# A change to a kernel

A Trainium2 kernel in raw Bass. Each change is traced through the code before it is run; then its result is given, and at the end why.

## The inputs

From the reference program:

~~~python
D_MODEL = 1024
BATCH = 1
SEQ = 512
DEPTH = 1
D_MIX = 2 * D_MODEL
SSD_INNER = D_MIX // 2
SSD_HEAD_DIM = 64
SSD_HEADS = SSD_INNER // SSD_HEAD_DIM
SSD_GROUPS = 2
SSD_HEADS_PER_GROUP = SSD_HEADS // SSD_GROUPS
SSD_STATE = 128
CONV_WIDTH = 4
CONV_DIM = SSD_INNER + 2 * SSD_GROUPS * SSD_STATE
CHUNK = 128
POOL_WINDOWS = (2, 4, 8, 16)
POOL_WIDTH = D_MIX - SSD_INNER
POOL_GROUP_DIM = POOL_WIDTH // len(POOL_WINDOWS)
IN_PROJ_DIM = SSD_INNER + CONV_DIM + SSD_HEADS + POOL_WIDTH
MEM_LEN = 256
XATTN_HEADS = 4
XATTN_HEAD_DIM = D_MODEL // XATTN_HEADS
D_FF = int(math.ceil((8 * D_MODEL / 3) / 256) * 256)
EPS = 1e-6
DEPTH_2 = 2
CHUNK_2 = 64
Q_BLOCK = 128
N_MIXERS = 2
HEAD_DIM = 128
N_MEM = 256
MEM_HEADS = 4
MEM_WIDTH = MEM_HEADS * HEAD_DIM
MIX_WIDTH = 2 * D_MODEL
CONV_WIDTH_2 = MIX_WIDTH - MEM_WIDTH
CONV_KERNEL = 31
ATT_HEADS = (MIX_WIDTH - MEM_WIDTH) // HEAD_DIM
ATT_WIDTH = ATT_HEADS * HEAD_DIM
IDX_HEADS = 8
IDX_DIM = 64
TOPK_MAX = 256
NEG = -1e30
def setup_inputs(seed=0):
    out = dict(first_inputs(seed))
    for name, value in second_inputs(seed + 1).items():
        if name != "x":
            out[name + "_2"] = value
    return out
def setup_inputs(seed=0):
    import zlib
    import numpy as np
    out = dict(_drawn_inputs(seed))
    spreads = {}
    factors = {'conv_b': 2.897,
     'd_skip': 5.67,
     'ssd_norm': 4.102,
     'pool_scale': 4.26,
     'xattn_norm': 8.0,
     'mem_norm': 8.0,
     'ffn_norm': 3.824,
     'mem_2': 3.003,
     'mem_ln_g_2': 8.0,
     'mem_ln_b_2': 8.0,
     'a_conv_b_2': 8.0,
     'a_ln_g_2': 5.576,
     'a_ln_b_2': 8.0,
     'a_w_mkv_2': 3.614,
     'a_post_b_2': 4.059,
     'b_w_mkv_2': 4.921,
     'b_post_b_2': 5.681}
    for name, (base, spread) in spreads.items():
        noise = np.random.default_rng([zlib.crc32(name.encode()), seed]).standard_normal(out[name].shape)
        drawn = base * np.exp(spread * noise) if base else spread * noise
        out[name] = __import__('jax').numpy.asarray(drawn.astype(out[name].dtype))
    for name, factor in factors.items():
        out[name] = (out[name] * factor).astype(out[name].dtype)
    return out
~~~

## The kernel

This version passes the check below. Parts that the changes do not touch are left out, as marked.

~~~python
from contextlib import ExitStack
import numpy as np
import concourse.bass as bass
from concourse import mybir
ALU = mybir.AluOpType
ACT = mybir.ActivationFunctionType
AX = mybir.AxisListType
F32 = mybir.dt.float32
F32R = mybir.dt.float32r
P = 128
D = 1024
DT = D // P
T = 512
TT = T // P
MEM = 256
MT = MEM // P
KT = 8
WC = 256
EPS = 1e-6
LN_EPS = 1e-5
SSD_INNER = 1024
HEADS = 16
HD = 64
GROUPS = 2
HPG = HEADS // GROUPS
# ... lines 26 to 28 left out
XS = SSD_INNER // P
CHUNKS = T // P
WINDOWS = (2, 4, 8, 16)
PAD = 15
D_FF = 2816
XH_ = 4
Z0, XBC0, DT0, V0 = 0, 1024, 2560, 2576
# ... lines 36 to 49 left out
    at, n = {}, 0
    for name, size in sizes:
        at[name] = n
# ... lines 53 to 59 left out
JOBS, N_JOBS = plan(
    [("kv1_k", 4), ("kv1_v", 4), ("xbc", 6), ("dt", 1), ("v", 4), ("z", 4), ("pool", 1), ("wo_pool", 4),
     ("wo_ssd", 4), ("q1", 4), ("kva_k", 2), ("kva_v", 2), ("wo1", 4)]
    + [x for c, n in enumerate(FF_CHUNKS) for x in ((f"gu{c}", n), (f"down{c}", 4))]
    + [("kvb_k", 2), ("kvb_v", 2), ("a_glu", GLU_1), ("a_qm", 2), ("a_glu2", CT_ - GLU_1), ("a_gate", 8), ("a_out", 8),
       ("b_k", 1), ("b_v", 1), ("b_qi", 2), ("b_qm", 2), ("b_q", 6), ("b_gate", 8), ("b_out", 8)])
def mem_early_tasks(layer, n):
    return ([(f"mv{layer}_{n // 2 - 1}", 1)] if n >= 2 and n % 2 == 0 else []) + ([(f"mp{layer}_{n // 2}", 2)] if n % 2 else [])
def mem_late_tasks(layer, n):
    return [(f"ms{layer}_{n // 2}", 2)] if n < 8 and n % 2 == 0 else []
# ... lines 70 to 75 left out
def logit_banks(u):
    return 2 if UNITS[u][0] < 2 else 4
def slot_tasks(s):
    return [(f"bV{u}", 1) for u in units_of(s - 3)] + (mem_early_tasks(1, s + 1) if s < 8 else []) + \
# ... lines 80 to 89 stand in the diff
    + [t for n in range(9) for t in mem_early_tasks(0, n) + mem_late_tasks(0, n)] + [("a_mean", 1), ("a_var", 1), ("mean_a", 1), ("var_a", 1)]
    + [(f"idx{g}", 4) for g in range(5)] + mem_late_tasks(1, 0) + [t for n in range(N_SLOTS) for t in slot_tasks(n)]
    + [("mean_b", 1), ("var_b", 1), ("out", 8)])
def taps_after():
# ... lines 94 to 102 left out
BANK, BEFORE, CONV_BEFORE = [], [], []
# ... lines 104 to 131 left out
def program(nc, A, out):
    with ExitStack() as ctx:
        def sem(name):
            return ctx.enter_context(nc.semaphore(name))
# ... lines 136 to 138 left out
        def at(name, shape, offset, dt=F32):
            return nc.alloc_sbuf_tensor_at(name, shape, dt, offset=offset)
# ... lines 141 to 145 left out
        KB = 1024
# ... lines 147 to 150 left out
        rX = region(16 * KB)
        x_hi = at("x_hi", [P, DT, T], rX, F32R)
        x_lo = at("x_lo", [P, DT, T], region(16 * KB), F32R)
        rY = region(48 * KB)
        y_hi = at("y_hi", [P, 12, T], rY, F32R)
        y_lo = at("y_lo", [P, 12, T], rY + 24 * KB, F32R)
        rM = region(16 * KB)
# ... lines 158 to 168 left out
        tri = at("tri", [P, P], region(512))
# ... lines 170 to 178 left out
        mem1 = at("mem1", [P, MT, D], rS + 16 * KB)
# ... lines 180 to 184 left out
        xdt = at("xdt", [P, HEADS, HD], rS)
        xdd = at("xdd", [P, HEADS, HD], rS + 4 * KB)
        o = rS + 16 * ROW
        zs = at("zs", [P, TT, D], o)
        wbuf = at("wbuf", [P, 2, ROW], rM + 16 * KB - 8 * ROW)
        bT = at("bT", [P, GROUPS, T], o + 16 * KB)
        cT = at("cT", [P, GROUPS, T], o + 20 * KB)
        b_nat = at("b_nat", [P, CHUNKS, GROUPS * STATE], o + 24 * KB)
        cbm = at("cbm", [P, CHUNKS, GROUPS, P], o + 28 * KB)
        assert 16 * ROW + 32 * KB <= 41 * KB
# ... lines 195 to 200 stand in the diff
              enumerate(("dt_", "adt", "acs", "eacs", "dtd", "cdec"))]
        dt_, adt, acs, eacs, dtd, cdec = sm
# ... lines 203 to 208 stand in the diff
        pT = at("pT", [P, MT, XH_, T], rS + 16 * KB)
        pr = at("pr", [P, 2, XH_, MEM], rY + 16 * KB)
        mem2 = at("mem2", [P, MT, D], rY + 40 * KB)
        sst = at("sst", [P, TT, 4, XH_], rSm)
# ... lines 213 to 218 left out
        hc = at("hc", [P, CT_, HP + T], rY)
        ya_lo = at("ya_lo", [P, 8, T], rY + 26112, F32R)
        cacc = at("cacc", [P, T], rY + 26112 + 16 * KB)
        ya0_hi = at("ya0_hi", [P, 4, T], rS, F32R)
        sqa = [nring[:, 0, :], nring[:, 1, :]] + [at(f"sqa{i}", [P, T], rY + 26112 + 8 * KB + i * 2 * KB)[:] for i in range(4)]
# ... lines 224 to 282 left out
        w_used = sem("w_used")
        g_free = [sem("g_free0"), sem("g_free1")]
        t_ready = sem("t_ready")
        t_free = [sem(f"t_free{i}") for i in range(4)]
        const_ready = sem("const_ready")
        dve_chain, act_chain, pool_chain = sem("dve_chain"), sem("act_chain"), sem("pool_chain")
# ... lines 289 to 297 left out
        conv_ready, silu_ready = sem("conv_ready"), sem("silu_ready")
        xs_ready = sem("xs_ready")
        dtx, sp_e, sp_l, adt_ready = sem("dtx"), sem("sp_e"), sem("sp_l"), sem("adt_ready")
        ac_ready, ac_exp, small_ready = sem("ac_ready"), sem("ac_exp"), sem("small_ready")
        d_hi, d_lo, d_ready, pool_group = sem("d_hi"), sem("d_lo"), sem("d_ready"), sem("pool_group")
# ... lines 303 to 309 stand in the diff
        ys_hi, ys_lo = sem("ys_hi"), sem("ys_lo")
        h_done = sem("h_done")
        q_ready, mx_ready, e_ready, p_ready, pT_ready = sem("q_ready"), sem("mx_ready"), sem("e_ready"), sem("p_ready"), sem("pT_ready")
        o_hi, o_lo = sem("o_hi"), sem("o_lo")
        mem2_n, m2_hi, m2_lo, mvar = sem("mem2_n"), sem("m2_hi"), sem("m2_lo"), sem("mvar")
# ... lines 315 to 331 left out
        def w_cols(name, c0, k0=0):
            w = A[name][0]
            return lambda c: w[k0 * P:(k0 + KT) * P, bass.ds(c0 + c, WC)].rearrange("(k p) c -> p k c", p=P)
        block = ctx.enter_context(nc.Block())
        @block.sync
        def _(sp):
            def slot_free(j):
                sp.wait_ge(w_split, j - 1)
            def load(j, par, src, kt=KT, c=(0, WC)):
                h = kt // 2
                for a, b in ((0, h), (h, kt)):
                    sp.dma_start(w_raw[:, par, a:b, c[0]:c[1]], src[:, a:b, :]).then_inc(w_loaded[par], 16)
            def stream(base, n, src, step=WC):
                def one(j, par, c, wait=True):
                    if wait:
                        slot_free(j)
                    load(j, par, src(c))
                if base < 2 or n < 4:
                    for i in range(n):
                        one(base + i, (base + i) % 2, i * step, base + i >= 2)
                    return
                with sp.Fori(0, n // 2) as t:
                    for i in range(2):
                        one(t * 2 + (base + i), (base + i) % 2, t * (2 * step) + i * step)
                for i in range(n // 2 * 2, n):
                    one(base + i, (base + i) % 2, i * step)
            for s, rows in enumerate(PARAM_SETS):
                r = 0
                for name, arr, n in rows:
# ... lines 361 to 368 left out
                    sp.dma_start(p_rows[r:r + n, s, :], v).then_inc(in_small, 16)
                    r += n
            sp.dma_start(mem1[:], A["mem"][0].rearrange("(m p) d -> p m d", p=P)).then_inc(in_mem1, 16)
            sp.dma_start(x_nat[:], A["x"][0].rearrange("(m p) d -> p m d", p=P)).then_inc(in_x, 16)
            for i, n in enumerate(("dt_bias", "a_log", "d_skip")):
                sp.dma_start(bc[:, i, :], A[n][0].partition_broadcast(P)).then_inc(in_bc, 16)
            stream(JOBS["kv1_k"], 4, w_cols("w_kv", 0))
            stream(JOBS["kv1_v"], 4, w_cols("w_kv", D))
            stream(JOBS["xbc"], 6, w_cols("w_in", XBC0))
            j = JOBS["dt"]
# ... lines 379 to 389 stand in the diff
            stream(JOBS["wo_ssd"] + 2, 2, w_cols("w_out_mix", 2 * WC))
            stream(JOBS["q1"], 4, w_cols("w_q", 0))
            stream(JOBS["kva_k"], 2, w_cols("a_w_mkv_2", 0))
            stream(JOBS["kva_v"], 2, w_cols("a_w_mkv_2", MH_ * P))
            stream(JOBS["wo1"], 4, w_cols("w_o", 0))
            sp.wait_ge(kv_ready, 1)
            sp.wait_ge(t_ready, TASKS[f"s1_{TT - 1}"] + 2)
            sp.dma_start(k_m[0][:], k_t[:]).then_inc(kv_moved, 16)
            sp.dma_start(v_m[0][:], v_t[:]).then_inc(kv_moved, 16)
            f0 = 0
            for c, n in enumerate(FF_CHUNKS):
                gu = A["w_gate_up"][0].rearrange("(k p) c -> p k c", p=P)
                base = JOBS[f"gu{c}"]
                with sp.Fori(0, n // 2) as t:
                    for i in range(2):
                        par = (base + i) % 2
                        slot_free(t * 2 + (base + i))
                        for h in range(2):
                            src = gu[:, :, bass.ds(t * (2 * P) + (h * D_FF + (f0 + i) * P), P)]
                            sp.dma_start(w_raw[:, par, :, h * P:(h + 1) * P], src).then_inc(w_loaded[par], 16)
# ... lines 410 to 420 left out
            with sp.Fori(0, GLU_1 // 2) as t:
                for i in range(2):
                    par = (base + i) % 2
                    slot_free(t * 2 + (base + i))
                    for h in range(2):
                        sp.dma_start(w_raw[:, par, :, h * P:(h + 1) * P], aw[:, :, bass.ds(t * (2 * P) + (h * CW + i * P), P)]).then_inc(w_loaded[par], 16)
            stream(JOBS["a_qm"], 2, w_cols("a_w_in_2", 2 * CW))
            for i in range(GLU_1, CT_):
                j = JOBS["a_glu2"] + i - GLU_1
                slot_free(j)
                for h in range(2):
                    c = h * CW + i * P
                    sp.dma_start(w_raw[:, j % 2, :, h * P:(h + 1) * P], aw[:, :, c:c + P]).then_inc(w_loaded[j % 2], 16)
# ... lines 434 to 436 left out
            def out_halves(base, w):
                for i in range(4):
                    j = base + i
                    slot_free(j)
                    for h, r0 in enumerate((AH, 0)):
                        src = w[r0 * P:(r0 + 4) * P, i * WC:(i + 1) * WC].rearrange("(k p) c -> p k c", p=P)
                        sp.dma_start(w_raw[:, j % 2, 4 * h:4 * h + 4, :], src).then_inc(w_loaded[j % 2], 16)
# ... lines 444 to 449 left out
            for n, (c0, src, w) in enumerate(((0, int(o[1]), P), (P, int(o[4]), ID), (P + ID, int(o[4]), ID))):
                sp.dma_start(w_raw[:, j % 2, :, c0:c0 + w], bw[:, :, src:src + w]).then_inc(w_loaded[j % 2], 16)
            j = JOBS["b_v"]
            slot_free(j)
            for n, (c0, src, w) in enumerate(((0, int(o[2]), P), (P, int(o[5]), IH))):
                sp.dma_start(w_raw[:, j % 2, :, c0:c0 + w], bw[:, :, src:src + w]).then_inc(w_loaded[j % 2], 16)
# ... lines 456 to 462 left out
            for i in range(8):
                sp.wait_ge(on_ready, i + 1)
                m, h = i // 2, i % 2
                sp.dma_start(out[0, m * P:(m + 1) * P, h * T:(h + 1) * T], onat[:, i % 2, :]).then_inc(out_done[i % 2], 16)
            for done_sem in out_done:
                sp.wait_ge(done_sem, 16 * 4)
        @block.gpsimd
        def _(pool):
            pool_n = [0]
            def link(ins):
                pool_n[0] += 1
                ins.then_inc(pool_chain, 1)
                pool.wait_ge(pool_chain, pool_n[0])
# ... lines 476 to 491 left out
            def job(j, par, loads, used):
                pool.wait_ge(w_loaded[par], loads)
                if used is not None:
                    pool.wait_ge(w_used, used)
# ... lines 496 to 547 left out
        def _(pe):
# ... lines 549 to 562 left out
            def products_as_ready(j, hi, lo, wait, kt=KT, k0=0):
# ... lines 564 to 572 left out
                last.then_inc(w_used, 1)
# ... lines 574 to 581 left out
            def jobs(base, n, work):
                def one(j, par, free):
                    slot(j, par, free)
                    work(par).then_inc(w_used, 1)
# ... lines 586 to 595 left out
            def bank(i):
                if BEFORE[i]:
                    pe.wait_ge(t_free[BANK[i]], BEFORE[i])
                return t_bank[:, BANK[i], :]
            def statistic(i, n, src, base, used):
# ... lines 601 to 606 left out
                last.then_inc(t_ready, 1)
            def sq(k):
                return nring[:, k % 2, :]
            def squares_sum(i, nth, k0, k1):
                if k0 == 0:
                    bank(i)
                for k in range(k0, k1):
# ... lines 614 to 617 left out
                    else:
                        last.then_inc(t_ready, 1)
# ... lines 620 to 625 left out
            last.then_inc(t_ready, 1)
            b = bank(1)
            n = SET_ROWS[4]
            nc.tensor.transpose(b[:, 0:n], p_rows[0:n, 4, :], ident[0:n, 0:n]).then_inc(t_ready, 1)
            pe.wait_ge(mem1_n, MT)
            for i in range(4):
# ... lines 632 to 636 left out
                last.then_inc(t_ready, 1)
            pe.wait_ge(in_x, 16)
            for k in range(DT):
# ... lines 640 to 642 left out
                last.then_inc(t_ready, 1)
# ... lines 644 to 647 left out
            def xbc_T(i):
                pe.wait_ge(silu_ready, i + 1)
                b = bank(TASKS["xbcT"] + i)
                src = acc[:, i % 2, 0:T] if i < XS else bT[:, i - XS, :]
                for c in range(CHUNKS):
                    last = nc.tensor.transpose(b[:, c * P:(c + 1) * P], src[:, c * P:(c + 1) * P], ident[:])
                last.then_inc(t_ready, 1)
# ... lines 655 to 662 left out
            jobs(JOBS["dt"], 1, lambda par: products_nat(par, x_hi, x_lo, TT, n=HEADS))
            with_v = JOBS["v"]
            jobs(with_v, 2, lambda par: products_T(par, x_hi, x_lo))
            pe.wait_ge(adt_ready, 1)
# ... lines 667 to 681 stand in the diff
                b = bank(TASKS["cb"] + i)
                for q in range(4):
                    c, g = (4 * i + q) // GROUPS, q % GROUPS
# ... lines 685 to 691 stand in the diff
            for g in range(4):
                if g == 0:
                    pe.wait_ge(g_free[(j + 1) % 2], (j + 1) // 2)
                if g >= 2:
# ... lines 696 to 700 left out
            pe.nop().then_inc(w_used, 1)
            for c in range(CHUNKS):
                pe.wait_ge(xdt_ready, c + 1)
                if c < CHUNKS - 1:
                    for g in range(GROUPS):
                        b = bank(TASKS[f"state{c}"] + g)
                        nc.tensor.matmul(b, b_nat[:, c, g * STATE:(g + 1) * STATE], xdd[:, g * HPG:(g + 1) * HPG, :],
                                         start=True, stop=True).then_inc(t_ready, 1)
                if c:
                    pe.wait_ge(prev_ready, c)
                    for g in range(GROUPS):
                        b = bank(TASKS[f"yoff{c}"] + g)
                        nc.tensor.matmul(b, cT[:, g, c * P:(c + 1) * P], prev[:, g * HPG:(g + 1) * HPG, :],
                                         start=True, stop=True).then_inc(t_ready, 1)
                pe.wait_ge(m_ready, c + 1)
                for g in range(GROUPS):
# ... lines 717 to 726 stand in the diff
                for g in range(2):
                    b = bank(TASKS[f"yT{c}"] + g)
                    for q in range(4):
                        k = 4 * g + q
                        last = nc.tensor.transpose(b[:, q * P:(q + 1) * P], yv[:, k * P:(k + 1) * P], ident[:])
                    last.then_inc(t_ready, 1)
            products_as_ready(JOBS["wo_ssd"], x_hi, x_lo, lambda k: pe.wait_ge(ys_lo, 8 * (CHUNKS - 1) + k + 1))
            pe.wait_ge(mem2_n, MT)
            for i in range(4):
                b = bank(TASKS["mem2"] + i)
# ... lines 737 to 740 left out
                last.then_inc(t_ready, 1)
# ... lines 742 to 749 left out
            def p_T(m):
                pe.wait_ge(p_ready, m + 1)
                for mm in range(MT):
# ... lines 753 to 755 left out
                    last.then_inc(t_ready, 1)
            def scores(m):
                for q in range(2):
# ... lines 759 to 764 left out
                    last.then_inc(t_ready, 1)
# ... lines 766 to 777 left out
            for i in range(8):
# ... lines 779 to 781 left out
                last.then_inc(t_ready, 1)
# ... lines 783 to 806 left out
            def mem_early(layer, n):
                vn = v_m[layer]
                if n >= 2 and n % 2 == 0:
# ... lines 810 to 816 left out
                    last.then_inc(t_ready, 1)
                if n % 2:
                    m = n // 2
                    pe.wait_ge(mm_prob, 4 * layer + m + 1)
                    for mm in range(MT):
# ... lines 822 to 824 left out
                        last.then_inc(t_ready, 1)
            def mem_late(layer, n):
                kT = k_m[layer]
                if n < 8 and n % 2 == 0:
                    m = n // 2
                    pe.wait_ge(qm_ready, 2 * layer + 2)
                    for q in range(2):
# ... lines 832 to 836 left out
                        last.then_inc(t_ready, 1)
# ... lines 838 to 851 left out
            last.then_inc(t_ready, 1)
            jobs(JOBS["a_gate"] + 7, 1, lambda par: products_T(par, x_hi, x_lo))
            statistic(TASKS["a_var"], CT_, lambda k: sqa[k % len(sqa)], (csq_ready, 0), csq_used)
            def out_first(base, parts, lo0):
# ... lines 856 to 865 left out
                last.then_inc(w_used, 1)
# ... lines 867 to 876 left out
            def indexer(g):
                for i in range(4 * g, 4 * g + 4):
# ... lines 879 to 883 left out
                    nc.tensor.matmul(b[:, 0:W_OF[qb]], qiT[r, h // 2, qb * P:(qb + 1) * P], kiT[r, 0:W_OF[qb]],
                                     start=True, stop=True).then_inc(t_ready, 1)
            def transposed(u):
                pe.wait_ge(up_ready, u + 1)
                for kt in range(UNITS[u][0] + 1):
# ... lines 889 to 891 left out
                    last.then_inc(t_ready, 1)
# ... lines 893 to 939 left out
            for i in range(8):
# ... lines 941 to 945 left out
                last.then_inc(t_ready, 1)
        @block.scalar
        def _(act):
            def copy(o, i, scale=1.0):
                return nc.scalar.activation(o, i, ACT.Copy, scale=scale)
            def ready(i):
                act.wait_ge(t_ready, i + 1)
                return t_bank[:, BANK[i], :]
            def free(ins, i):
                ins.then_inc(t_free[BANK[i]], 1)
            act_n = [0]
            def link(ins):
                act_n[0] += 1
                ins.then_inc(act_chain, 1)
                act.wait_ge(act_chain, act_n[0])
# ... lines 961 to 966 left out
            def root(i, e=0):
# ... lines 968 to 970 left out
                act.nop().then_inc(t_free[BANK[i]], 1)
                act.nop().then_inc(std_ready, 1)
            def evac_pair(j, dst):
                act.wait_ge(w_used, j + 1)
# ... lines 975 to 980 left out
            nc.scalar.activation(mstat[:, 2:4], mstat[:, 0:2], ACT.Sqrt, bias=eps[:, 0:1], scale=1.0 / D).then_inc(mem1_sq, 1)
# ... lines 982 to 989 left out
            act.nop().then_inc(t_free[1], 1)
# ... lines 991 to 996 left out
            for k in range(DT):
# ... lines 998 to 1001 left out
                act.nop().then_inc(t_free[BANK[i]], 1)
# ... lines 1003 to 1007 left out
            for i in range(4):
# ... lines 1009 to 1011 left out
                act.wait_ge(w_used, j + 1)
                copy(k1[:, 2 * i:2 * i + 2, :], g_bank[:, 2 * (j % 2):2 * (j % 2) + 2, 0:MEM]).then_inc(g_free[j % 2], 1)
            for i in range(4):
                j = JOBS["kv1_v"] + i
                act.wait_ge(w_used, j + 1)
# ... lines 1017 to 1022 left out
            def raw_pair(i, base):
                j = base + i
                act.wait_ge(w_used, j + 1)
# ... lines 1026 to 1038 left out
            def silus(i):
                for f in range(2):
                    t = 2 * i + f
                    act.wait_ge(conv_ready, t + 1)
                    if t < XS:
                        dst = acc[:, f, 0:T]
                    elif t < XS + GROUPS:
                        dst = bT[:, t - XS, :]
                    else:
                        dst = cT[:, t - XS - GROUPS, :]
                    nc.scalar.activation(dst, acc[:, f, 0:T], ACT.Silu).then_inc(silu_ready, 1)
            def xbc_by_token(i):
                for f in range(2):
# ... lines 1052 to 1060 left out
                    act.nop().then_inc(t_free[BANK[r]], 1)
# ... lines 1062 to 1068 left out
            nc.scalar.activation(t2[:], t2[:], ACT.Exp).then_inc(sp_e, 1)
# ... lines 1070 to 1076 left out
                    copy(y_hi[:, k, :], acc[:, f, PAD:PAD + T]).then_inc(d_hi, 1)
            d_split(0)
            raw_pair(1, JOBS["v"])
            d_split(1)
            act.wait_ge(ac_ready, 1)
# ... lines 1082 to 1094 stand in the diff
                j = JOBS["z"] + i
                act.wait_ge(w_used, j + 1)
                for b in range(2):
                    ins = nc.scalar.activation(zs[:, 2 * b:2 * b + 2, i * WC:(i + 1) * WC],
# ... lines 1099 to 1101 left out
                act.nop().then_inc(zs_ready, 1)
            j = JOBS["pool"]
            for g in range(4):
                act.wait_ge(pool_group, g + 1)
# ... lines 1106 to 1116 stand in the diff
                    b = ready(TASKS[f"yT{c}"] + g)
                    for q in range(4):
                        k = 4 * g + q
                        copy(x_hi[:, k, c * P:(c + 1) * P], b[:, q * P:(q + 1) * P], col["ssd_norm"](k)).then_inc(ys_hi, 1)
            act.wait_ge(mvar, 1)
            nc.scalar.activation(mstat[:, 52:54], mstat[:, 52:54], ACT.Sqrt, bias=eps[:, 1:2]).then_inc(mvar_root, 1)
            for i in range(4):
                b = ready(TASKS["mem2"] + i)
# ... lines 1125 to 1132 left out
            def raw_hi_and_square(nth, h0, gain, hi):
                for i in range(4):
                    for k in (2 * i, 2 * i + 1):
                        act.wait_ge(h_done, h0 + k + 1)
# ... lines 1137 to 1141 left out
            def p_T(m):
                for mm in range(MT):
# ... lines 1144 to 1147 left out
                    act.nop().then_inc(t_free[BANK[i]], 1)
            def kv_evac(j, values, i, k_, v_):
                act.wait_ge(w_used, j + 1)
# ... lines 1151 to 1157 left out
            def exps1(m):
                act.wait_ge(mx_ready, m + 1)
                if m >= 2:
                    act.wait_ge(t_ready, TASKS[f"pT1_{m - 2}"] + 2)
                for q in range(2):
                    i = TASKS[f"s1_{m}"] + q
                    b = ready(i)
                    for s in range(2):
                        h = 2 * q + s
                        last = nc.scalar.activation(pr[:, m % 2, h, :], b[:, s * MEM:(s + 1) * MEM], ACT.Exp,
                                                    bias=sst[:, m, 1, h:h + 1], scale=1.0 / 16, accum_out=sst[:, m, 2, h:h + 1])
                    link(last)
                    act.nop().then_inc(t_free[BANK[i]], 1)
# ... lines 1171 to 1232 left out
            def glu_sigmoid(j, i):
                act.wait_ge(w_used, j + 1)
# ... lines 1235 to 1239 left out
            def qm_evac(layer, i, base):
                j = base + i
                act.wait_ge(w_used, j + 1)
# ... lines 1243 to 1245 left out
            def gate_evac(j, tile):
                act.wait_ge(w_used, j + 1)
# ... lines 1248 to 1250 left out
            def mem_early(layer, n):
                if n >= 2 and n % 2 == 0:
# ... lines 1253 to 1256 left out
                    act.nop().then_inc(t_free[BANK[i]], 1)
                    act.nop().then_inc(mm_o, 1)
                if n % 2:
                    m = n // 2
                    for mm in range(MT):
# ... lines 1262 to 1264 left out
                        act.nop().then_inc(t_free[BANK[i]], 1)
                        act.nop().then_inc(mm_pT, 1)
            def mem_late(layer, n):
                if n < 8 and n % 2 == 0:
                    m = n // 2
                    act.wait_ge(mm_max, 4 * layer + m + 1)
                    if m:
                        act.wait_ge(t_ready, TASKS[f"mp{layer}_{m - 1}"] + 2)
                    for q in range(2):
                        i = TASKS[f"ms{layer}_{m}"] + q
                        b = ready(i)
                        for s in range(2):
                            h = 2 * q + s
                            last = nc.scalar.activation(prm[:, h, :], b[:, s * MEM:(s + 1) * MEM], ACT.Exp,
                                                        bias=mst[:, 4 * layer + m, 1, h:h + 1], scale=float(P) ** -0.5,
                                                        accum_out=mst[:, 4 * layer + m, 2, h:h + 1])
                        link(last)
                        act.nop().then_inc(t_free[BANK[i]], 1)
# ... lines 1283 to 1333 left out
            for k in range(CT_):
                act.wait_ge(cn_ready, k + 1)
                nc.scalar.activation(hc[:, k, HP:HP + T], hc[:, k, HP:HP + T], ACT.Silu, bias=col["a_ln_b"](k),
                                     scale=col["a_ln_g"](k)).then_inc(cs_ready, 1)
# ... lines 1338 to 1442 left out
            act.wait_ge(w_used, JOBS["b_gate"] + 8)
# ... lines 1444 to 1446 left out
            for i in range(8):
# ... lines 1448 to 1452 left out
                act.nop().then_inc(t_free[BANK[r]], 1)
                act.nop().then_inc(on_ready, 1)
        @block.vector
        def _(dve):
            v = nc.vector
            chain = [0]
            def link(ins, behind=0):
                ins.then_inc(dve_chain, 1)
                chain[0] = chain[0] + 1
                dve.wait_ge(dve_chain, chain[0] - behind)
            def done(ins, *signals):
                link(ins)
                for s in signals:
                    dve.nop().then_inc(s, 1)
            def ready(i):
                dve.wait_ge(t_ready, i + 1)
                return t_bank[:, BANK[i], :]
# ... lines 1470 to 1481 left out
            def add_to_residual(base, n=4):
                for i in range(n):
                    j = base + i
                    dve.wait_ge(w_used, j + 1)
# ... lines 1486 to 1503 left out
            def rms_lo(base, k):
                dve.wait_ge(nhi_ready, base + k + 1)
                v.tensor_tensor(x_lo[:, k, :], nring[:, k % 2, :], x_hi[:, k, :].bitcast(F32), ALU.subtract).then_inc(nlo_ready, 1)
            dve.wait_ge(mem1_sq, 1)
            link(v.reciprocal(mstat[:, 4:6], mstat[:, 2:4]))
            for m in range(MT):
                v.tensor_scalar(mem1[:, m, :], mem1[:, m, :], mstat[:, 4 + m:5 + m], None, ALU.mult).then_inc(mem1_n, 1)
# ... lines 1511 to 1520 left out
            dve.wait_ge(t_ready, TASKS["x"] + DT)
# ... lines 1522 to 1526 left out
            for t in range(XT):
                f = t % 2
                dve.wait_ge(raw_ready, t + 1)
                if t >= 2:
                    dve.wait_ge(silu_ready, t - 1)
                    if t - 2 < XS:
                        dve.wait_ge(t_ready, TASKS["xbcT"] + t - 2 + 1)
# ... lines 1534 to 1540 left out
            dve.wait_ge(w_used, j + 1)
# ... lines 1542 to 1555 left out
            def window(i):
                w = WINDOWS[i]
                for f in range(2):
# ... lines 1559 to 1565 left out
                    src, s = raw, 1
                    bufs = {1: (acc,), 2: (wbuf, acc), 3: (acc, wbuf, acc), 4: (wbuf, acc, wbuf, acc)}[i + 1]
                    for b in bufs:
                        link(v.tensor_tensor(b[:, f, PAD:PAD + T], src[:, f, PAD:PAD + T], src[:, f, PAD - s:PAD - s + T], ALU.add))
                        src, s = b, 2 * s
# ... lines 1571 to 1573 left out
                    v.scalar_tensor_tensor(a[:, 16:T], a[:, 16:T], 1.0 / w, r[:, 16:T], ALU.mult, ALU.subtract).then_inc(d_ready, 1)
                for f in range(2):
                    k = 2 * i + f
                    dve.wait_ge(d_hi, k + 1)
                    v.tensor_tensor(y_lo[:, k, :], acc[:, f, PAD:PAD + T], y_hi[:, k, :].bitcast(F32), ALU.subtract).then_inc(d_lo, 1)
                dve.wait_ge(d_lo, 2 * i + 2)
            def bcast(t, c, n):
                return t[:, c, :].unsqueeze(2).to_broadcast([P, HEADS, n])
            window(0)
            r = TASKS["acs"]
            b = ready(r)
            fl = "p c h -> p (c h)"
            link(v.tensor_copy(acs[:].rearrange(fl), b[:, 0:64]))
            v.tensor_tensor(dtd[:].rearrange(fl), b[:, 64:128], acs[:].rearrange(fl), ALU.subtract)
            done(v.tensor_copy(cdec[:].rearrange(fl), b[:, 64:128]), t_free[BANK[r]], ac_ready)
            window(1)
            dve.wait_ge(ac_exp, 1)
            link(v.tensor_tensor(dtd[:], dtd[:], dt_[:], ALU.mult))
            window(2)
            window(3)
# ... lines 1594 to 1613 stand in the diff
                    dve.wait_ge(xs_ready, XS + GROUPS)
                ins = v.tensor_tensor(xdt[:], xv, bcast(dt_, c, HD), ALU.mult)
                if c < CHUNKS - 1:
                    ins = v.tensor_tensor(xdd[:], xv, bcast(dtd, c, HD), ALU.mult)
# ... lines 1618 to 1625 stand in the diff
            for k in range(8):
                dve.wait_ge(yp_hi, k + 1)
                ins = v.scalar_tensor_tensor(y_lo[:, k, :], g_bank[:, 2 * ((j + 1 + k // 2) % 2) + k % 2, :], col["pool_scale"](k),
                                             y_hi[:, k, :].bitcast(F32), ALU.mult, ALU.subtract)
                done(ins, yp_lo, *([g_free[j % 2]] * (k == 7)))
            for c in range(CHUNKS):
                xv = xs_nat(c).rearrange("p (h d) -> p h d", h=HEADS)
                halves = [slice(g * HPG, (g + 1) * HPG) for g in range(2)]
                if c:
                    dve.wait_ge(t_ready, TASKS[f"yT{c - 1}"] + 2)
                    for g in range(2):
                        r = TASKS[f"yoff{c}"] + g
                        b = ready(r).rearrange("p (h d) -> p h d", h=HPG)
                        v.tensor_tensor(y_nat[:, halves[g], :], b, eacs[:, c, halves[g]].unsqueeze(2).to_broadcast([P, HPG, HD]),
                                        ALU.mult).then_inc(t_free[BANK[r]], 1)
                    if c < CHUNKS - 1:
                        link(v.tensor_tensor(prev[:], prev[:], bcast(cdec, c, HD), ALU.mult))
                if c < CHUNKS - 1:
                    for g in range(2):
# ... lines 1645 to 1650 left out
                        if g == 0:
                            ins.then_inc(t_free[BANK[r]], 1)
                        else:
                            done(ins, t_free[BANK[r]], prev_ready)
                link(v.tensor_tensor(xdd[:], xv, bc[:, 2, :].unsqueeze(2).to_broadcast([P, HEADS, HD]), ALU.mult))
                for g in range(2):
                    r = TASKS[f"ydiag{c}"] + g
                    b = ready(r).rearrange("p (h d) -> p h d", h=HPG)
                    other = y_nat if c else xdd
                    ins = v.tensor_tensor(y_nat[:, halves[g], :], other[:, halves[g], :], b, ALU.add)
                    if g == 0:
                        ins.then_inc(t_free[BANK[r]], 1)
                    else:
                        done(ins, t_free[BANK[r]])
                if c:
# ... lines 1666 to 1673 stand in the diff
                    chunk_inputs(c + 1)
                j = JOBS["wo_pool"] + c
                dve.wait_ge(w_used, j + 1)
                for f in range(2):
# ... lines 1678 to 1681 left out
                    else:
                        done(ins, h_done, g_free[j % 2])
                for g in range(2):
                    r = TASKS[f"yT{c}"] + g
                    b = ready(r)
# ... lines 1687 to 1704 left out
            for m in range(MT):
                v.tensor_scalar(mem2[:, m, :], mem2[:, m, :], mstat[:, 40 + 2 * m:41 + 2 * m], mstat[:, 54 + m:55 + m],
                                ALU.subtract, ALU.mult).then_inc(mem2_n, 1)
            def m2_lo_part(k):
                dve.wait_ge(m2_hi, k + 1)
                v.tensor_tensor(m_lo[:, k, :], m2ring[:, k % 2, :], m_hi[:, k, :].bitcast(F32), ALU.subtract).then_inc(m2_lo, 1)
# ... lines 1711 to 1720 left out
            def residual_and_lo(base, nth, gain, hi, lo):
                for i in range(4):
                    j = base + i
                    dve.wait_ge(w_used, j + 1)
# ... lines 1725 to 1731 left out
                    for k in (2 * i, 2 * i + 1):
                        dve.wait_ge(nhi_ready, nth * DT + k + 1)
                        v.scalar_tensor_tensor(lo[:, k, :], hT[:, k, :], gain(k), hi[:, k, :].bitcast(F32),
                                               ALU.mult, ALU.subtract).then_inc(nlo_ready, 1)
# ... lines 1736 to 1738 left out
            for i in range(4):
                j = JOBS["q1"] + i
                dve.wait_ge(w_used, j + 1)
# ... lines 1742 to 1775 left out
            for c, n in enumerate(FF_CHUNKS):
                with loop(n // 2, 4) as t:
                    for i in range(2):
                        par = (JOBS[f"gu{c}"] + i) % 2
                        tile = t * 2 + (f0 + i + 1)
                        dve.wait_ge(w_used, t * 2 + (JOBS[f"gu{c}"] + i + 1))
# ... lines 1782 to 1787 left out
                        v.tensor_tensor(y_lo[:, d, :], ga[:, i:i + 1, :], y_hi[:, d, :].bitcast(F32), ALU.subtract).then_inc(ff_lo, 1)
                f0 += n
                add_to_residual(JOBS[f"down{c}"])
            def final_lo(k):
                dve.wait_ge(nhi_ready, 3 * DT + k + 1)
                v.tensor_tensor(x_lo[:, k, :], hT[:, k, :], x_hi[:, k, :].bitcast(F32), ALU.subtract).then_inc(nlo_ready, 1)
# ... lines 1794 to 1828 left out
            for b in range(2):
                dve.wait_ge(t_free[2 + b], CONV_BEFORE[b])
# ... lines 1831 to 2048 left out
~~~

## The check

Each version is built for the chip and then run in the instruction-level simulator with its race detector on. The run must end, and the outputs must be finite and agree with the reference within bounds. A version can fail by a data race, a semaphore race, a deadlock, NaN or inf, wrong values, a read of memory that it has not written, or a refusal by the build. The simulator fills memory that was never written with NaN and refuses most reads of bytes that still belong to an earlier tile. The race detector takes semaphore waits and drains, with what follows from them, as order. Queue order serves between TensorE's matmuls and transposes, except in the row-tile case below; on another engine it does not order a compute instruction's write after an earlier compute instruction's read, whatever the distance. It also counts as data races, when nothing orders them, two engines on one PSUM bank and 32-partition quadrant, reads included; two matmuls from different row tiles of one tiling mode into one bank and quadrant; and two Pool instructions in which different Q7 cores both read or both write the same 16 partitions, the cores being counted from each operand's start partition. A wait on an engine's compute instruction covers its earlier compute instructions. Most reads of SBUF or PSUM bytes last written under another tensor's name are refused, padding included.

## Change 1, to the kernel above

~~~diff
--- before.py
+++ after.py
@@ -80,10 +80,10 @@
         [(f"bT{u}", UNITS[u][0] + 1) for u in units_of(s - 2)] + ([("idx5", 4)] if s == 0 else []) + \
         [(f"bL{u}", logit_banks(u)) for u in units_of(s)] + (mem_late_tasks(1, s + 1) if s < 8 else [])
 TASKS, N_TASKS = plan(
-    [("params", 2), ("mem1", 4), ("x", DT), ("stat1", 1), ("xbcT", XS + GROUPS), ("acs", 1), ("cb", 2), ("abc0", 4)]
+    [("params", 2), ("mem1", 4), ("x", DT), ("stat1", 1), ("xbcT", XS + GROUPS), ("acs", 1), ("acsT", 1), ("cb", 2)]
     + [t for c in range(CHUNKS) for t in
        ([(f"state{c}", 2)] * (c < CHUNKS - 1) + [(f"yoff{c}", 2)] * (c > 0) + [(f"ydiag{c}", 2)]
-        + [(f"abc{c + 1}", 4)] * (c < CHUNKS - 1) + [(f"yT{c}", 2)])]
+        + [(f"yT{c}", 2)])]
     + [("mem2", 4), ("stat2", 1)]
     + [("s1_0", 2), ("s1_1", 2)] + [t for m in range(TT) for t in [(f"pT1_{m}", 2)] + ([(f"s1_{m + 2}", 2)] if m < TT - 2 else [])]
     + [("pv1", 8), ("stat3", 1), ("stat4", 1)]
@@ -195,6 +195,9 @@
         xs01 = at("xs01", [P, 2, D], rY + 16 * KB)
         xs23 = at("xs23", [P, 2, D], rY + 40 * KB)
         m_ = at("m_", [P, HEADS, P], rM)
+        m_xs = at("m_xs", [P, HEADS, P], rY + 16 * KB)
+        m_xl = at("m_xl", [P, DT, T], rX + 16 * KB)
+        acsT = at("acsT", [P, T], rM + 9 * KB)
         y_nat = at("y_nat", [P, HEADS, HD], rM + 8 * KB)
         prev = at("prev", [P, HEADS, HD], rM + 12 * KB)
         sm = [at(n, [P, CHUNKS, HEADS], rSm + 256 * i) for i, n in
@@ -203,6 +206,15 @@
         t1, t2, t3 = [at(n, [P, CHUNKS, HEADS], rM + 8 * KB + 256 * i) for i, n in enumerate(("t1", "t2", "t3"))]
         ysum = at("ysum", [P, 4, 2], rSm + 1536)
         inv_n = at("inv_n", [P, 4, 16], rSm + 1600)
+        acs_rows = nc.dram_tensor("acs_rows", (CHUNKS, HEADS, P), F32, kind="Internal").ap()
+        def decays(c, h0=0, h1=HEADS):
+            if c == 1:
+                return m_xl[:, h0 // 2:h1 // 2, 2 * P:4 * P].rearrange("p k (i q) -> p k i q", i=2)
+            return (m_xs if c == 3 else m_)[:, h0:h1, :].rearrange("p (k i) q -> p k i q", i=2)
+        def decay_of(c, h):
+            if c == 1:
+                return m_xl[:, h // 2, (2 + h % 2) * P:(3 + h % 2) * P]
+            return (m_xs if c == 3 else m_)[:, h, :]
         def xs_nat(c):
             return (xs01 if c < 2 else xs23)[:, c % 2, :]
         qT = at("qT", [P, DT, T], rS)
@@ -303,7 +315,8 @@
         mvar_root, m2_t = sem("mvar_root"), sem("m2_t")
         yp_hi, yp_lo = sem("yp_hi"), sem("yp_lo")
         zs_ready = sem("zs_ready")
-        diff_ready, seg_ready, m_ready = sem("diff_ready"), sem("seg_ready"), sem("m_ready")
+        acs_moved, acs_out, in_abc, relu_d = sem("acs_moved"), sem("acs_out"), [sem(f"in_abc{c}") for c in range(CHUNKS)], sem("relu_d")
+        seg_ready, m_ready = sem("seg_ready"), sem("m_ready")
         cb_ready = sem("cb_ready")
         xdt_ready, prev_ready, prev_used = sem("xdt_ready"), sem("prev_ready"), sem("prev_used")
         y_ready, ysq_ready, yr_ready, yn_ready = sem("y_ready"), sem("ysq_ready"), sem("yr_ready"), sem("yn_ready")
@@ -379,11 +392,30 @@
             slot_free(j)
             load(j, j % 2, A["w_in"][0][:, DT0:DT0 + HEADS].rearrange("(k p) c -> p k c", p=P), c=(0, HEADS))
             stream(JOBS["v"], 4, w_cols("w_in", V0))
-            stream(JOBS["z"], 4, w_cols("w_in", Z0))
+            def broadcast_decays(c):
+                src = acs_rows[c].rearrange("(k i) q -> k i q", i=2).partition_broadcast(P)
+                dst = decays(c)
+                for h in range(2):
+                    sp.dma_start(dst[:, 4 * h:4 * h + 4], src[:, 4 * h:4 * h + 4]).then_inc(in_abc[c], 16)
+            sp.wait_ge(acs_moved, 1)
+            sp.dma_start(acs_rows.rearrange("c h q -> h c q"), acsT[0:HEADS, :].rearrange("h (c q) -> h c q", c=CHUNKS)).then_inc(acs_out, 16)
+            stream(JOBS["z"], 2, w_cols("w_in", Z0))
+            sp.wait_ge(acs_out, 16)
+            broadcast_decays(0)
+            stream(JOBS["z"] + 2, 2, w_cols("w_in", Z0 + 2 * WC))
             j = JOBS["pool"]
             slot_free(j)
             load(j, j % 2, A["pool_w"][0].rearrange("g (k p) c -> p (g k) c", p=P))
-            stream(JOBS["wo_pool"], 4, w_cols("w_out_mix", 0, 8))
+            stream(JOBS["wo_pool"], 1, w_cols("w_out_mix", 0, 8))
+            sp.wait_ge(w_used, JOBS["z"] + 4)
+            broadcast_decays(1)
+            stream(JOBS["wo_pool"] + 1, 1, w_cols("w_out_mix", WC, 8))
+            sp.wait_ge(t_ready, TASKS["ydiag0"] + 2)
+            broadcast_decays(2)
+            stream(JOBS["wo_pool"] + 2, 1, w_cols("w_out_mix", 2 * WC, 8))
+            sp.wait_ge(y_ready, 2)
+            broadcast_decays(3)
+            stream(JOBS["wo_pool"] + 3, 1, w_cols("w_out_mix", 3 * WC, 8))
             stream(JOBS["wo_ssd"], 2, w_cols("w_out_mix", 0))
             sp.wait_ge(y_ready, CHUNKS)
             sp.dma_start(mem2[:], A["mem_2"][0].rearrange("(m p) d -> p m d", p=P)).then_inc(in_mem2, 16)
@@ -667,15 +699,11 @@
             b = bank(TASKS["acs"])
             nc.tensor.matmul(b[:, 0:64], tri[:], adt[:].rearrange("p c h -> p (c h)"), start=True, stop=True)
             nc.tensor.matmul(b[:, 64:128], ones[:], adt[:].rearrange("p c h -> p (c h)"), start=True, stop=True).then_inc(t_ready, 1)
+            b = bank(TASKS["acsT"])
+            for c in range(CHUNKS):
+                last = nc.tensor.matmul(b[0:HEADS, c * P:(c + 1) * P], adt[:, c, :], tri[:], start=True, stop=True)
+            last.then_inc(t_ready, 1)
             jobs(with_v + 2, 2, lambda par: products_T(par, x_hi, x_lo))
-            def a_bc(c):
-                for q in range(4):
-                    b = bank(TASKS[f"abc{c}"] + q)
-                    for i in range(4):
-                        h = 4 * q + i
-                        last = nc.tensor.matmul(b[:, i * P:(i + 1) * P], adt[:, c, h:h + 1].to_broadcast([P, P]), tri[:],
-                                                start=True, stop=True)
-                    last.then_inc(t_ready, 1)
             jobs(JOBS["z"], 2, lambda par: products_nat(par, x_hi, x_lo, TT))
             pe.wait_ge(silu_ready, XT)
             for i in range(2):
@@ -685,7 +713,6 @@
                     last = nc.tensor.matmul(b[:, q * P:(q + 1) * P], bT[:, g, c * P:(c + 1) * P], cT[:, g, c * P:(c + 1) * P],
                                             start=True, stop=True)
                 last.then_inc(t_ready, 1)
-            a_bc(0)
             jobs(JOBS["z"] + 2, 2, lambda par: products_nat(par, x_hi, x_lo, TT))
             j = JOBS["pool"]
             slot(j, j % 2, j // 2)
@@ -717,10 +744,8 @@
                     b = bank(TASKS[f"ydiag{c}"] + g)
                     for i in range(HPG):
                         h = g * HPG + i
-                        last = nc.tensor.matmul(b[:, i * HD:(i + 1) * HD], m_[:, h, :], xdt[:, h, :], start=True, stop=True)
+                        last = nc.tensor.matmul(b[:, i * HD:(i + 1) * HD], decay_of(c, h), xdt[:, h, :], start=True, stop=True)
                     last.then_inc(t_ready, 1)
-                if c < CHUNKS - 1:
-                    a_bc(c + 1)
                 jobs(JOBS["wo_pool"] + c, 1, lambda par: products_T(par, y_hi, y_lo))
                 pe.wait_ge(yn_ready, c + 1)
                 yv = y_nat[:].rearrange("p h d -> p (h d)")
@@ -1082,13 +1107,23 @@
             nc.scalar.activation(eacs[:], acs[:], ACT.Exp)
             nc.scalar.activation(dtd[:], dtd[:], ACT.Exp)
             nc.scalar.activation(cdec[:], cdec[:], ACT.Exp).then_inc(ac_exp, 1)
+            r = TASKS["acsT"]
+            b = ready(r)
+            link(copy(acsT[0:HEADS, :], b[0:HEADS, :]))
+            act.nop().then_inc(t_free[BANK[r]], 1)
+            act.nop().then_inc(acs_moved, 1)
             raw_pair(2, JOBS["v"])
             d_split(2)
             raw_pair(3, JOBS["v"])
             d_split(3)
             def decay(c):
-                act.wait_ge(diff_ready, c + 1)
-                nc.scalar.activation(m_[:], m_[:], ACT.Exp).then_inc(seg_ready, 1)
+                act.wait_ge(in_abc[c], 32)
+                for h in range(HEADS):
+                    d = decay_of(c, h)
+                    ins = nc.scalar.activation(d, d, ACT.Relu, bias=acs[:, c, h:h + 1], scale=-1.0)
+                    ins.then_inc(relu_d, 1)
+                act.wait_ge(relu_d, HEADS * (c + 1))
+                nc.scalar.activation(decays(c), decays(c), ACT.Exp, scale=-1.0).then_inc(seg_ready, 1)
             for i in range(4):
                 if i == 2:
                     decay(0)
@@ -1106,11 +1141,11 @@
                 for f in range(2):
                     copy(y_hi[:, 2 * g + f, :], g_bank[:, 2 * ((j + 1 + g) % 2) + f, :], col["pool_scale"](2 * g + f)).then_inc(yp_hi, 1)
             for c in range(CHUNKS):
+                if c < CHUNKS - 1:
+                    decay(c + 1)
                 act.wait_ge(y_ready, c + 1)
                 link(nc.scalar.activation(xdd[:], y_nat[:], ACT.Square, accum_out=ysum[:, c, 0:1]))
                 nc.scalar.activation(ysum[:, c, 1:2], ysum[:, c, 0:1], ACT.Sqrt, bias=eps[:, 0:1], scale=1.0 / SSD_INNER).then_inc(ysq_ready, 1)
-                if c < CHUNKS - 1:
-                    decay(c + 1)
                 act.wait_ge(yr_ready, c + 1)
                 copy(y_nat[:], y_nat[:], ysum[:, c, 0:1]).then_inc(yn_ready, 1)
                 for g in range(2):
@@ -1594,20 +1629,8 @@
             for i in range(2):
                 r = TASKS["cb"] + i
                 b = ready(r).rearrange("p (c q) -> p c q", c=4)
-                v.tensor_tensor(cbm[:, 2 * i:2 * i + 2].rearrange("p c g q -> p (c g) q"), b,
-                                tri[:].unsqueeze(1).to_broadcast([P, 4, P]), ALU.mult).then_inc(t_free[BANK[r]], 1)
-            def diff(c):
-                for q in range(4):
-                    r = TASKS[f"abc{c}"] + q
-                    b = ready(r)
-                    for i in range(4):
-                        h = 4 * q + i
-                        ins = v.tensor_scalar(m_[:, h, :], b[:, i * P:(i + 1) * P], acs[:, c, h:h + 1], 0.0, ALU.subtract, ALU.min)
-                    if q < 3:
-                        ins.then_inc(t_free[BANK[r]], 1)
-                    else:
-                        done(ins, t_free[BANK[r]], diff_ready)
-            diff(0)
+                done(v.tensor_tensor(cbm[:, 2 * i:2 * i + 2].rearrange("p c g q -> p (c g) q"), b,
+                                     tri[:].unsqueeze(1).to_broadcast([P, 4, P]), ALU.mult), t_free[BANK[r]])
             def chunk_inputs(c):
                 xv = xs_nat(c).rearrange("p (h d) -> p h d", h=HEADS)
                 if c == 0:
@@ -1618,8 +1641,8 @@
                 ins.then_inc(xdt_ready, 1)
                 dve.wait_ge(seg_ready, c + 1)
                 for g in range(GROUPS):
-                    ms = m_[:, g * HPG:(g + 1) * HPG, :]
-                    ins = v.tensor_tensor(ms, ms, cbm[:, c, g, :].unsqueeze(1).to_broadcast([P, HPG, P]), ALU.mult)
+                    ms = decays(c, g * HPG, (g + 1) * HPG)
+                    ins = v.tensor_tensor(ms, ms, cbm[:, c, g, :].unsqueeze(1).unsqueeze(1).to_broadcast([P, HPG // 2, 2, P]), ALU.mult)
                 ins.then_inc(m_ready, 1)
             chunk_inputs(0)
             j = JOBS["pool"]
@@ -1666,8 +1689,6 @@
                     link(v.tensor_tensor(y_nat[:], y_nat[:], xdd[:], ALU.add))
                 dve.wait_ge(zs_ready, 4)
                 v.tensor_tensor(y_nat[:], y_nat[:], zs[:, c, :].rearrange("p (h d) -> p h d", h=HEADS), ALU.mult).then_inc(y_ready, 1)
-                if c < CHUNKS - 1:
-                    diff(c + 1)
                 dve.wait_ge(ysq_ready, c + 1)
                 v.reciprocal(ysum[:, c, 0:1], ysum[:, c, 1:2]).then_inc(yr_ready, 1)
                 if c < CHUNKS - 1:
~~~

### Trace

1. The diff, in order.
- Tasks: the `abc*` tasks (4 × 4 = 16) go and `acsT` (1) follows `acs`. This shifts `BANK`/`BEFORE` for all later tasks.
- New SBUF names: `m_xs` (rY+16K, 8 KiB), `m_xl` (rX+16K, 16 KiB), `acsT` (rM+9K, 2 KiB).
- `acs_rows` in DRAM, with helpers `decays` and `decay_of`.
- Semaphores: `diff_ready` goes; `acs_moved`, `acs_out`, four `in_abc`, `relu_d` arrive.
- SP: one store, four broadcast loads, and the z and wo_pool streams cut up.
- PE: `acsT` matmuls replace `a_bc`; ydiag reads `decay_of`.
- ACT: evacuates `acsT`, runs Relu then Exp, and `decay(c+1)` moves before `y_ready`.
- DVE: cbm goes through `done`, `diff` goes, the mask multiply uses 4-D views.

2. Arithmetic. The old value was exp(min(acs[q] − acs[k], 0)), with q along the free dimension and k the partition. The new one is `ACT.Relu, bias=acs[:, c, h:h+1], scale=-1.0` on acs[q], giving max(acs[k] − acs[q], 0), then Exp with scale −1. These are equal. The matmul with lhsT `adt[:, c, :]` and rhs `tri` gives out[h,q] = Σ adt[k,h]·tri[k,q], the transpose of the `acs` product, shape [16,128] at column c·128. Four matmuls with `start=True` share a bank but use disjoint columns and none accumulates, so clearing written-bits does no harm, as the Trainium skill's PSUM page states. Only rows 0:16 are read.

3. DRAM path. `acs_rows` (4,16,128) is stored through an "h c q" view, [16,4,128] on both sides, so every element is written. SP waits `acs_out` 16 before the first broadcast; the Trainium skill's DMA page says the full 16 means all data landed. Each broadcast is two halves [128,4,2,128], k 0:4 and 4:8, into `in_abc[c]`. ACT waits 32, the sum of both, so no partial count passes. Each chunk has its own semaphore.

4. View indexing. For c=1, head h sits at row h//2, columns (2+h%2)·128; the view `2*P:4*P` split as (i q) agrees for h=0 (row 0, 256), h=7 (row 3, 384) and h=15 (row 7, 384). For the others `(k i)` gives h = 2k+i. DVE takes heads 0:8 as k 0:4 and 8:16 as 4:8; cbm broadcasts to [P,4,2,128], three free dims. The Vector pages name three-pattern 3-D operands for tensor_tensor, and partitions are carried apart from step/num pairs, so this fits.

5. Does the DMA into `m_` (rM 0–8K, chunk 0) meet earlier readers? SP waited `acs_moved`, after ACT's linked copy, after PE's acsT; PE had then finished the kv1 products. The windows still run, but `wbuf` starts at rM+16K−8·ROW; the assert bounds ROW by 576, so it starts at 11.5K or above. `acsT` ends at 11K and `t1..t3` end at 8.75K. Clear. `y_nat` (8–12K) overwrites `acsT`: DVE writes it first at ydiag0, after `seg_ready`, after `in_abc[0]`, after the store finished. Closed.

6. `m_xl` on x_lo's bytes. x_lo's region follows rX's 16 KiB; the allocator lines are left out, but consecutive regions make rX+16K plausible. Readers of x_lo before the SSD output end with the z products, and `sp.wait_ge(w_used, JOBS["z"] + 4)` counts all four. Pool and wo_pool read y_hi/y_lo. Later x_lo writes land per chunk: chunks 0 and 1 in columns 0:256, outside the view; chunk 2 writes 256:384 after DVE waited ydiag1. wo_ssd then reads columns rewritten under x_lo's name by all four chunks.

7. `m_` again for c=2: `sp.wait_ge(t_ready, TASKS["ydiag0"] + 2)` covers both ydiag0 groups; PE had waited `m_ready`, so DVE's writes are older. `m_xs` for c=3 covers xs01: `sp.wait_ge(y_ready, 2)` comes from DVE's chunk-1 multiply, later than the xdt, xdd and d_skip reads of xs01. y_hi rows 0..7 end at rY+16K, where `m_xs` begins. `pr` reuses the bytes after s1 scores, which follow ydiag3 on PE.

8. In-place order on ACT. The 16 Relus increment `relu_d`; waits are 16, 32, 48, 64 for c=0..3, before the Exp reads. Exp increments `seg_ready`, DVE waits c+1, then PE waits `m_ready`. Bias reads of `acs` follow `ac_ready`. No gap.

9. Removed `diff` links: was one ordering other accesses? cbm is now linked by `done`, so `chunk_inputs(0)` reads finished data. Its xdt/xdd writes come after window(3), which ends with `dve.wait_ge(d_lo, 2 * i + 2)`, covering earlier DVE reads of raw and acc. After `y_ready`, the reciprocal waits `ysq_ready`, which follows the linked Square into xdd. The next y_nat write waits yT. Nothing was leaning on `diff`.

10. Banks. PE order acs, acsT, cb0, cb1, state0 matches the plan. acsT is freed once by ACT, after the linked read; every other new task keeps one free. If banks rotate over four, state0 takes the banks of acs and acsT, ydiag0 those of cb. acsT needs the bank of a late xbcT task, which ACT frees in `xbc_by_token`; its calls sit in left-out lines. The bank planner and the later conv's reserved counts are left out too, though `CONV_BEFORE` looks derived from the plan.

11. Deadlock around z: could ACT's `decay(0)` before z+2 stall SP? `acs_moved` needs only dt, v0, v1 and window(0). SP passes v loads, stores, loads z0 and z1, waits `acs_out`, then issues chunk 0; none needs z+2 evacuated. ACT proceeds, frees g banks, and PE finishes z.

12. Deadlock in the chunk loop. in_abc[1] needs w_used z+4 and wo_pool+0's slot, i.e. z+3 split: reachable before PE's chunk 0. in_abc[2] needs ydiag0, which needs no wo_pool product; PE's wo_pool+0 is already loaded. ACT's early `decay(1)` therefore clears before `y_ready` 1. in_abc[3] needs `y_ready` 2, which needs wo_pool+0 used, seg_ready 2 and ydiag1; wo_pool+1 is loaded before SP waits. ACT at c=2 waits in_abc[3] while chunk-1 work is already complete on ACT, so yT1 is not held. wo_pool+3's slot needs only wo_pool+1 split. Acyclic.

13. Stream cuts. With n < 4 the static branch uses parity (base+i)%2, and column starts 0, WC, 2·WC, 3·WC reproduce the original. Semaphores grow by 6; the total is unseen.

14. No fault stands in the printed lines. The riskiest access is the DMA over x_lo's bytes as `m_xl`, closed by `sp.wait_ge(w_used, JOBS["z"] + 4)`. Remaining doubt is the unseen bank planner and aliases. Forecast: it passes.

Verdict before the run: it passes the check (chance of passing: 80 in 100).

### Result

The version passed the check.

## Why change 1 passed

A near version failed with a data race:

~~~text
RaceCondition: Single-core race (core 0)
WRITE(wbuf_85) without proper synchronization with prior op READ(acsT_95) that updates acs_out to 16, but this WRITE only waited on acs_out >= 0. The prior op is SDMA packets on HWDGE queue of SP (qSPDynamicHW) engines 0,1,2,3,4,5,6,7,8,9,10,11,12,13,14,15 (#64 on engine 0).
Prior Instruction I-317 :  SP DMACopy wait:S[acs_moved]>=1 out=[dt.float32@acs_rows_set:[[128, 16], [2048, 4], [1, 128]]] in=[dt.float32@acsT_95_set:[[512, 16], [128, 4], [1, 128]]] queue=qSPDynamicHW mode=Copy oob_is_err=True cce_op=AluOpType.bypass single_packet=False ant_dge_precooked=True  update:S[acs_out]+=16
[cut]
~~~

From that version to this one:

~~~diff
--- before.py
+++ after.py
@@ -198,5 +198,5 @@
         m_xs = at("m_xs", [P, HEADS, P], rY + 16 * KB)
         m_xl = at("m_xl", [P, DT, T], rX + 16 * KB)
-        acsT = at("acsT", [P, T], rM + 10 * KB)
+        acsT = at("acsT", [P, T], rM + 9 * KB)
         y_nat = at("y_nat", [P, HEADS, HD], rM + 8 * KB)
         prev = at("prev", [P, HEADS, HD], rM + 12 * KB)
@@ -316,5 +316,5 @@
         yp_hi, yp_lo = sem("yp_hi"), sem("yp_lo")
         zs_ready = sem("zs_ready")
-        acs_moved, acs_out, in_abc, relu_d = sem("acs_moved"), sem("acs_out"), sem("in_abc"), sem("relu_d")
+        acs_moved, acs_out, in_abc, relu_d = sem("acs_moved"), sem("acs_out"), [sem(f"in_abc{c}") for c in range(CHUNKS)], sem("relu_d")
         seg_ready, m_ready = sem("seg_ready"), sem("m_ready")
         cb_ready = sem("cb_ready")
@@ -397,5 +397,5 @@
                 dst = decays(c)
                 for h in range(2):
-                    sp.dma_start(dst[:, 4 * h:4 * h + 4], src[:, 4 * h:4 * h + 4]).then_inc(in_abc, 16)
+                    sp.dma_start(dst[:, 4 * h:4 * h + 4], src[:, 4 * h:4 * h + 4]).then_inc(in_abc[c], 16)
             sp.wait_ge(acs_moved, 1)
             sp.dma_start(acs_rows.rearrange("c h q -> h c q"), acsT[0:HEADS, :].rearrange("h (c q) -> h c q", c=CHUNKS)).then_inc(acs_out, 16)
@@ -1118,5 +1118,5 @@
             d_split(3)
             def decay(c):
-                act.wait_ge(in_abc, 32 * (c + 1))
+                act.wait_ge(in_abc[c], 32)
                 for h in range(HEADS):
                     d = decay_of(c, h)
@@ -1630,6 +1630,6 @@
                 r = TASKS["cb"] + i
                 b = ready(r).rearrange("p (c q) -> p c q", c=4)
-                v.tensor_tensor(cbm[:, 2 * i:2 * i + 2].rearrange("p c g q -> p (c g) q"), b,
-                                tri[:].unsqueeze(1).to_broadcast([P, 4, P]), ALU.mult).then_inc(t_free[BANK[r]], 1)
+                done(v.tensor_tensor(cbm[:, 2 * i:2 * i + 2].rearrange("p c g q -> p (c g) q"), b,
+                                     tri[:].unsqueeze(1).to_broadcast([P, 4, P]), ALU.mult), t_free[BANK[r]])
             def chunk_inputs(c):
                 xv = xs_nat(c).rearrange("p (h d) -> p h d", h=HEADS)
~~~

The tightest spot is the small gap in `rM` that holds `acsT`. SP's store may still be reading `acsT` while DVE runs its remaining windows, which write `wbuf` and take no wait on `acs_out`. Only disjoint bytes keep the two apart.

`acsT` is 2 KiB at `rM + 9 * KB`, so it covers bytes 9216 to 11264. `t1`, `t2`, `t3` end at 8960. `wbuf` starts at 16384 − 8·`ROW`, and `assert 16 * ROW + 32 * KB <= 41 * KB` bounds `ROW` by 576, so the start is at least 11776.

The near version used `rM + 10 * KB`, ending at 12288. The window slices `PAD:PAD + T` need `ROW` of at least 527, so `wbuf` starts no later than 12168 and at least 120 bytes are shared. That is the message's pair: WRITE(`wbuf_85`) against READ(`acsT_95`) by I-317, with "only waited on acs_out >= 0". The writer is likely `window(2)` or `window(3)`, since the message does not print its line.

The deciding rule is in the stated check and the message: a compute write after an SP DMA's read of the same bytes needs a wait from which that DMA's completion follows. The later overwrite by `y_nat` has that order through `acs_out`, `in_abc[0]` and `seg_ready`.

On a chip. No chip run of this version is shown, and a pass in the simulator leaves that open.

The trace in hindsight. Step 5 decided it: it put `acsT`'s end at 11K and `wbuf`'s start at 11.5K or above, which is the point the near run tests.

Step 9, "Nothing was leaning on `diff`", is false: in the old code `diff(0)`'s `done` was a DVE wait between the `cbm` writes and their reads in `chunk_inputs(0)`; the change puts `done` on `cbm` itself.

Step 11, "needs only dt, v0, v1 and window(0)", is false: ACT calls `d_split(1)`, which copies `window(1)`'s result, before the `acsT` copy. No cycle follows, since `window(1)` does not need `acsT`.

Step 10 guessed the bank rotation, and step 6 the placement of `x_lo`, from left-out lines. The pass settles the doubts about bank plan and aliases for the simulator.

To carry over. When a new buffer is squeezed between live ones and a DMA reads it, add up its end and its neighbour's start in bytes. If they overlap and the neighbour holds nothing that is still read, look for a wait from which that DMA's completion follows before the neighbour's next write, or add one, and see that the new buffer's own write is ordered after the neighbour's earlier accesses; otherwise keep their bytes disjoint.
